# A change to a kernel

A Trainium2 kernel in raw Bass. Each change is traced through the code before it is run; then its result is given, and at the end why.

## The inputs

From the reference program:

~~~python
D_MODEL = 1024
BATCH = 1
SEQ = 128
DEPTH = 2
DEC_BATCH = 1
DEC_SEQ = 128
PAST_LEN = 128
GRID_W = 64
MIX_WIDTH = D_MODEL
HEAD_DIM = 64
ATT_WIDTH = MIX_WIDTH // 2
N_ATT_HEADS = ATT_WIDTH // HEAD_DIM
N_KV_HEADS = N_ATT_HEADS // 4
ML_WIDTH = MIX_WIDTH - ATT_WIDTH
N_ML_HEADS = 4
ML_HEAD_DIM = ML_WIDTH // N_ML_HEADS
MLSTM_CHUNK = 64
Q_BLOCK = 128
ROPE_BASE = 10000.0
N_EXPERTS = 16
N_EXPERT_GROUPS = 4
EXPERTS_PER_GROUP = N_EXPERTS // N_EXPERT_GROUPS
TOP_K = 2
D_EXPERT = 512
EPS = 1e-6
IN_WIDTHS = (ATT_WIDTH, N_KV_HEADS * HEAD_DIM, N_KV_HEADS * HEAD_DIM,
             ML_WIDTH, ML_WIDTH, ML_WIDTH, ML_WIDTH, 2 * N_ML_HEADS, 2 * N_ML_HEADS)
D_IN = sum(IN_WIDTHS)
kernel_name = 'hybrid_mlstm_gqa_grouped_moe_diffusion_step'
_drawn_inputs = setup_inputs
def setup_inputs(seed: int = 0) -> dict:
    key = jax.random.key(seed)
    ks = jax.random.split(key, 26)
    nrm = lambda k, shape, s=1.0: jax.random.normal(k, shape, jnp.float32) * s
    L = DEPTH
    return {
        'x_prompt': nrm(ks[0], (BATCH, SEQ, D_MODEL)),
        'x_sample': nrm(ks[1], (DEC_BATCH, DEC_SEQ, D_MODEL)),
        'c': nrm(ks[2], (DEC_BATCH, D_MODEL)),
        'cache_k': nrm(ks[3], (DEC_BATCH, L, PAST_LEN, N_KV_HEADS, HEAD_DIM)),
        'cache_v': nrm(ks[4], (DEC_BATCH, L, PAST_LEN, N_KV_HEADS, HEAD_DIM)),
        'state_C': nrm(ks[5], (DEC_BATCH, L, 2, N_ML_HEADS, ML_HEAD_DIM, ML_HEAD_DIM), 0.3),
        'state_n': nrm(ks[6], (DEC_BATCH, L, 2, N_ML_HEADS, ML_HEAD_DIM), 0.3),
        'state_m': nrm(ks[7], (DEC_BATCH, L, 2, N_ML_HEADS), 0.5),
        'c_ctx': nrm(ks[8], (D_MODEL,)),
        'w_mod': nrm(ks[9], (L, D_MODEL, 6 * D_MODEL), 0.5 * D_MODEL ** -0.5),
        'b_mod': nrm(ks[10], (L, 6 * D_MODEL), 0.02),
        'g_mix': 1.0 + nrm(ks[11], (L, D_MODEL), 0.1),
        'g_ffn': 1.0 + nrm(ks[12], (L, D_MODEL), 0.1),
        'w_in': nrm(ks[13], (L, D_MODEL, D_IN), D_MODEL ** -0.5),
        'b_igate': nrm(ks[14], (L, 2, N_ML_HEADS), 0.1),
        'b_fgate': jnp.linspace(3.0, 6.0, N_ML_HEADS, dtype=jnp.float32) + nrm(ks[15], (L, 2, N_ML_HEADS), 0.1),
        'g_q': 1.0 + nrm(ks[16], (L, HEAD_DIM), 0.1),
        'g_k': 1.0 + nrm(ks[17], (L, HEAD_DIM), 0.1),
        'g_mh': 1.0 + nrm(ks[18], (L, ML_WIDTH), 0.1),
        'w_out': nrm(ks[19], (L, MIX_WIDTH, D_MODEL), MIX_WIDTH ** -0.5),
        'w_router': nrm(ks[20], (D_MODEL, N_EXPERTS), D_MODEL ** -0.5),
        'b_router': nrm(ks[21], (N_EXPERTS,), 0.01),
        'w_e_gate': nrm(ks[22], (L, N_EXPERTS, D_MODEL, D_EXPERT), D_MODEL ** -0.5),
        'w_e_up': nrm(ks[23], (L, N_EXPERTS, D_MODEL, D_EXPERT), D_MODEL ** -0.5),
        'w_e_down': nrm(ks[24], (L, N_EXPERTS, D_EXPERT, D_MODEL), D_EXPERT ** -0.5),
    }
def setup_inputs(seed=0):
    import zlib
    import numpy as np
    out = dict(_drawn_inputs(seed))
    spreads = {}
    factors = {'g_q': 5.595, 'state_m': 2.681}
    for name, (base, spread) in spreads.items():
        noise = np.random.default_rng([zlib.crc32(name.encode()), seed]).standard_normal(out[name].shape)
        drawn = base * np.exp(spread * noise) if base else spread * noise
        out[name] = __import__('jax').numpy.asarray(drawn.astype(out[name].dtype))
    for name, factor in factors.items():
        out[name] = (out[name] * factor).astype(out[name].dtype)
    return out
~~~

## The kernel

This version passes the check below. Parts that the changes do not touch are left out, as marked.

~~~python
from collections import deque
from contextlib import ExitStack
import numpy as np
import concourse.bass as bass
from concourse import mybir
F32 = mybir.dt.float32
I32 = mybir.dt.int32
BF16 = mybir.dt.bfloat16
ALU = mybir.AluOpType
ACT = mybir.ActivationFunctionType
AX_X = mybir.AxisListType.X
P = 128
D = 1024
KD = D // P
DEPTH = 2
NB = 2
TOK = NB * P
GRID_W = 64
HD = 64
NQ = 8
NKV = 2
MH = 4
MD = 128
ML = MH * MD
E = 16
# ... lines 26 to 30 left out
SLOTS = 32
PLACES = NB * SLOTS
PAIRS = E // 2
QUADS = E // 4
# ... lines 35 to 50 left out
ROW_LOADS, GATE_LOADS, SMALL_LOADS, LAYER_LOADS, STATE_OUTS = 5, 7, 6, 3, 4
# ... lines 52 to 93 left out
def bank_plan():
# ... lines 95 to 97 left out
    def put(key, bank, signalled=True):
        plan[key] = (bank, uses[bank], fulls[bank])
        uses[bank] += 1
        fulls[bank] += signalled
# ... lines 102 to 108 left out
    for l in range(DEPTH):
# ... lines 110 to 161 left out
        for b in range(NB):
            put((("logits", b), l), 4 + b)
        turn("router")
# ... lines 165 to 181 stand in the diff
        for i in range(4):
            put((("y", i), l), 4 + i)
    for r in range(4):
# ... lines 185 to 188 left out
def weight_plan():
# ... lines 190 to 192 left out
    def put(key):
        slot = order.popleft()
        plan[key] = (slot, uses.get(slot, 0), last.get(slot))
        uses[slot] = uses.get(slot, 0) + 1
        last[slot] = key
        order.append(slot)
# ... lines 199 to 203 left out
    for l in range(DEPTH):
# ... lines 205 to 219 left out
        for p in range(PAIRS):
# ... lines 221 to 224 left out
def build(nc, t):
    banks, weights = bank_plan(), weight_plan()
    with ExitStack() as ctx:
        def sem(name):
            return ctx.enter_context(nc.semaphore(name))
        def sb(name, shape, dt=F32, where=ctx):
            return where.enter_context(nc.sbuf_tensor(name, shape, dt))
# ... lines 232 to 236 left out
        xT = sb("xT", [P, KD, TOK])
# ... lines 238 to 241 left out
        wg = sb("wg", [P, DEPTH * KD * NG + 16])
        wr = sb("wr", [P, KD, E])
        gbc = sb("gbc", [64, DEPTH, 2])
# ... lines 245 to 262 stand in the diff
        count_i = sb("count_i", [P, DEPTH], I32)
        hT = sb("hT", [P, KD, TOK])
        ident = cst[:, C_ID:C_ID + P]
        keep = cst[:, C_KEEP:C_KEEP + 2 * P].rearrange("p (d t) -> p d t", d=2)
        with ExitStack() as mixer:
            work = sb("work", [P, NB * MH * 2 * (MD + 1)], where=mixer)
# ... lines 269 to 271 left out
            kw = sb("kw", [P, 2, MH, MD], where=mixer)
            mv = sb("mv", [P, NB, MH, MD + 1], where=mixer)
# ... lines 274 to 276 left out
            kT0 = sb("kT0", [P, NKV, P], where=mixer)
            kT1 = sb("kT1", [P, NKV, 2 * P], where=mixer)
# ... lines 279 to 282 left out
        sq = work[:, 0:KD * TOK].rearrange("p (k t) -> p k t", k=KD)
# ... lines 284 to 287 left out
        Cn = qk[:, :, :].rearrange("p b n -> p (b n)")[:, 0:8 * (MD + 1)].rearrange("p (g e) -> p g e", g=8)
# ... lines 289 to 292 left out
        on = qkr[:, :, 0:NQ * HD]
        inter_s = hT.ap().rearrange("p k t -> p (k t)")[:, MH * TOK:MH * TOK + 6 * (MD + 1)].rearrange("p (n d e) -> p n d e", n=3, d=2)
        with ExitStack() as experts:
            over = sb("over", [P, KD * WB], where=experts)
            lists = sb("lists", [P, KD, TOK], where=experts)
            xe = sb("xe", [P, KD, 4 * PLACES], where=experts)
# ... lines 299 to 301 left out
            beside = sb("beside", [P, len(BESIDE), KD * WB], where=experts)
        ex = exhid[:, 0:F]
        hid = exhid[:, F:2 * F].rearrange("p (k q) -> p k q", k=KF)
# ... lines 305 to 310 stand in the diff
        gpick = lists[:, 4:8, :].rearrange("p k t -> p (k t)").rearrange("p (q b c) -> p q b c", q=QUADS, b=NB)
        hidT = ex[:, :].rearrange("p (k c) -> p k c", k=KF)
        scat = lists[:, 4:8, :]
        early = ye[:, :, :].rearrange("p b d -> p (b d)")
        awr = early[:, 0:(KD * NB + 1) * E]
        lr = early[:, 512:512 + TOK]
        cmpa = early[:, 768:768 + P].rearrange("p (n i j) -> p n i j", i=4, j=4)
        late = lists[:, 0:4, :].rearrange("p k t -> p (k t)")
        spick, sgate = (late[:, c:c + PLACES].rearrange("p (b c) -> p b c", b=NB) for c in (0, PLACES))
        sscat = late[0:PLACES, 128:128 + P]
        shid = late[:, 384:384 + KF * PLACES].rearrange("p (k c) -> p k c", k=KF)
# ... lines 322 to 335 left out
        layer_in, state_out = sem("layer_in"), sem("state_out")
        names = ("ones_set cond_exp cond_silu mod_ready square_a square_v xr_ready h_a h_v h_p gate_plus awr_ready sdot_ready log1p scan_diff scan_exp "
                 "decay_exp decay_ready qk_sq qk_ssq qk_rstd qk_ready score_max kw_ready "
                 "head_rstd ml_ready head_sum part_ready c0_ready logit_max logit_exp mask_ready pick_ready gates_ready "
                 "gpick_ready silu_exp silu_step gated_ready").split()
        (ones_set, cond_exp, cond_silu, mod_ready, square_a, square_v, xr_ready, h_a, h_v, h_p, gate_plus, awr_ready, sdot_ready, log1p, scan_diff, scan_exp,
         decay_exp, decay_ready, qk_sq, qk_ssq, qk_rstd, qk_ready, score_max, kw_ready,
         head_rstd, ml_ready, head_sum, part_ready, c0_ready, logit_max, logit_exp, mask_ready, pick_ready, gates_ready,
# ... lines 344 to 353 left out
        def full(eng, key):
            bank, _, n = banks[key]
            eng.wait_ge(bank_full[bank], n + 1)
            return ps[bank]
        def taken(eng, *keys):
            for key in keys:
                bank, n, _ = banks[key]
                eng.wait_ge(bank_read[bank], n + 1)
        def free(key):
            return bank_read[banks[key][0]]
# ... lines 364 to 377 left out
        def largest(eng, l):
            taken(eng, ("count", l))
            return eng.value_load(count_i[0:1, l:l + 1], min_val=0, max_val=TOK)
# ... lines 381 to 385 left out
        def turned(p):
            return p % 2 if p < PAIRS - 2 else 0
        def out_rows(p):
            if p < PAIRS - 2:
# ... lines 390 to 393 left out
        def squares_before(l, which):
# ... lines 395 to 403 left out
        def _(sp):
# ... lines 405 to 410 left out
            def expert_read(l, p, i):
                if i in (0, 2):
                    sp.wait_ge(first_read, 2 * PAIRS * l + 2 * p + i // 2 + 1)
# ... lines 414 to 471 left out
            for l in range(DEPTH):
# ... lines 473 to 484 left out
                for p in range(PAIRS):
                    parts = 2 if p == PAIRS - 1 else 1
                    for i, w in enumerate(blocks):
# ... lines 488 to 490 left out
                        if last is None or last[1] < l:
                            if slot in BESIDE:
                                full(sp, ("o01", l))
                            elif slot == OVER:
                                full(sp, (("mlT", 1), l))
                                sp.wait_ge(state_out, 16 * STATE_OUTS * (l + 1))
# ... lines 497 to 505 left out
                for j in range(2):
                    slot = weights["expert", l, PAIRS - 1, 4 + j][0]
                    sp.dma_start(slot_space(slot).rearrange("p (k n) -> p k n", k=KF)[:, KF // 2:KF, :],
                                 w_down[l, 2 * PAIRS - 2 + j, :, KF // 2:KF, :]).then_inc(last_half, 16)
# ... lines 510 to 527 left out
        def _(pe):
            def begin(key):
                bank, n, _ = banks[key]
                if n > 0:
                    pe.wait_ge(bank_read[bank], n)
                return ps[bank]
            def done(key, ins):
                ins.then_inc(bank_full[banks[key][0]], 1)
# ... lines 536 to 632 left out
            def warm(key, n, width=512):
                begin(key)
                for _ in range(n):
                    pe.matmul(ps[banks[key][0]][:, 0:width], zeros[:, :].broadcast_to([P, P]), zeros[:, :].broadcast_to([P, width]), start=True, stop=True)
# ... lines 637 to 677 left out
            for l in range(DEPTH):
# ... lines 679 to 919 left out
                for h in range(MH):
                    bank = begin((("C", h), l))
                    for d in range(2):
                        mm = pe.matmul(bank[:, d * (MD + 1):(d + 1) * (MD + 1)], kw[:, d, h, :], mv[:, 0, h, :],
# ... lines 924 to 928 left out
                done(("nT", l), pe.transpose(bank[0:8, 0:P], Cn[:, :, MD], ident))
# ... lines 930 to 935 left out
                for b in range(NB):
                    bank = begin((("mlT", b), l))
                    pe.wait_ge(ml_ready, NB * l + b + 1)
                    for h in range(MH):
                        mm = pe.transpose(bank[:, h * P:(h + 1) * P], og[:, b, h * MD:(h + 1) * MD], ident)
# ... lines 941 to 943 left out
                for i in range(4):
                    w = landed(("out", l, i // 2)).rearrange("p (k n) -> p k n", k=KD)
                    bank = begin((("mix", i), l))
                    for j in range(2):
                        c = (2 * (i % 2) + j) * P
                        for k in range(KD):
                            if i == 0 and j == 0 and k == MH:
                                taken(pe, (("mlT", 0), l), (("mlT", 1), l))
                            mm = pe.matmul(bank[:, j * TOK:(j + 1) * TOK], w[:, k, c:c + P], cat[:, k, :],
# ... lines 953 to 979 left out
                else:
                    warm((("tok", 0), l), 9)
# ... lines 982 to 996 left out
                else:
                    warm((("tok", 1), l), 4)
# ... lines 999 to 1002 left out
                pe.matmul(bank[:, 0:E], keep[:, 0, :], m[0], start=True, stop=True)
                done(("pos", l), pe.matmul(bank[:, E:2 * E], keep[:, 0, :], m[1], start=True, stop=True))
# ... lines 1005 to 1020 stand in the diff
                    for part in range(2):
# ... lines 1022 to 1032 stand in the diff
                    done(key, mm)
                def turn_hidden(p):
                    taken(pe, (("up", p), l))
# ... lines 1036 to 1040 left out
                def down(p):
                    w = [landed(("expert", l, p, 4 + j)).rearrange("p (k n) -> p k n", k=KF) for j in range(2)]
                    taken(pe, (("turn", p), l))
                    for part in range(2 if p == PAIRS - 1 else 1):
                        ks = range(2 * part, 2 * part + 2) if p == PAIRS - 1 else range(KF)
                        if part == 1:
                            pe.wait_ge(last_half, 32 * (l + 1))
                        for half in range(2):
                            key = (("down", p, half), l)
                            bank = begin(key) if part == 0 else ps[banks[key][0]]
                            for k in ks:
                                for g in range(4):
                                    j, b = g % 2, (g // 2 + turned(p)) % 2
                                    c = j * PLACES + b * SLOTS
# ... lines 1055 to 1060 left out
                def scatter_quad(q, lo, hi):
                    for dj in range(lo, hi):
                        if dj % 4 == 0:
                            taken(pe, (("down", 2 * q + 1, dj // 4), l))
                        for b in range(NB):
                            pe.matmul(sums(b, dj), ye[:, b, dj * P:(dj + 1) * P], scat[:, q, b * P:(b + 1) * P],
                                      start=False, stop=False, skip_group_check=True)
                def scatter_pair(p, lo, hi):
                    for dj in range(lo, hi):
                        if dj % 4 == 0:
                            taken(pe, (("down", p, dj // 4), l))
                        for b in range(NB):
                            r = slice(PLACES * b, PLACES * b + PLACES)
                            mm = pe.matmul(sums(b, dj), ye[r, p % 2, dj * P:(dj + 1) * P], scat[r, p // 2, p % 2 * P:(p % 2 + 1) * P],
                                           start=False, stop=False, skip_group_check=True)
                            if p == PAIRS - 1 and dj % 4 == 3:
                                done((("y", 2 * b + dj // 4), l), mm)
                def scatter_maps():
                    pe.wait_ge(gpick_ready, l + 1)
                    for q in range(QUADS):
                        bank = begin((("scat", q), l))
                        for b in range(NB):
                            if q + 1 < QUADS:
                                mm = pe.transpose(bank[:, b * P:(b + 1) * P], gpick[:, q, b, :], ident)
                            else:
                                for j in range(2):
                                    c = (j + b) % 2 * PLACES
                                    mm = pe.matmul(bank[PLACES * b:PLACES * b + PLACES, j * P:(j + 1) * P],
                                                   gpick[:, q, b, c:c + PLACES], ident, start=True, stop=True)
                        done((("scat", q), l), mm)
                def clear_sums():
                    for i in range(4):
                        taken(pe, (("scat", i), l))
                        begin((("y", i), l))
                        pe.matmul(ps[4 + i][:, :], zeros[:, :].broadcast_to([P, P]), zeros[:, :].broadcast_to([P, 512]), start=True, stop=False,
                                  skip_group_check=True)
# ... lines 1097 to 1103 stand in the diff
                        scatter_maps()
                    elif p == PAIRS - 1:
                        scatter_pair(p - 1, 0, 4)
# ... lines 1107 to 1127 stand in the diff
                done(("count", l), mm)
                for p in range(PAIRS):
                    pair(p)
                def spill(e, c):
                    n = SPILLS * e + c + 1
                    pe.wait_ge(spill_pick[l], n)
                    for k in range(KD):
                        for b in range(NB):
                            at = k * PLACES + b * SLOTS
                            pe.matmul(ps[0][:, at:at + SLOTS], htok[:, b, k, :], spick[:, b, :], start=True, stop=True)
# ... lines 1138 to 1142 left out
                    for u in range(2):
                        w = spill_weights(u).rearrange("p (k n) -> p k n", k=KD)
                        for k in range(KD):
                            mm = pe.matmul(ps[2 + u][0:PLACES, :], xe[:, k // 4, (k % 4) * PLACES:(k % 4 + 1) * PLACES], w[:, k, :],
# ... lines 1147 to 1149 left out
                    for k in range(KF):
                        mm = pe.matmul(ps[1][:, k * PLACES:(k + 1) * PLACES], hid[0:PLACES, k, :], ident[0:PLACES, 0:PLACES],
# ... lines 1152 to 1155 left out
                    for half in range(2):
                        for k in range(KF):
                            mm = pe.matmul(ps[half][0:PLACES, :], shid[:, k, :], w[:, k, half * 512:(half + 1) * 512],
# ... lines 1159 to 1167 left out
                with pe.If(limit[0] > SLOTS):
                    taken(pe, (("down", PAIRS - 1, 0), l), (("down", PAIRS - 1, 1), l))
# ... lines 1170 to 1172 left out
                scatter_pair(PAIRS - 1, 0, KD)
# ... lines 1174 to 1181 left out
        def _(act):
# ... lines 1183 to 1192 left out
            for r in range(4):
                b, half = r // 2, r % 2
                bank = full(act, ("x", r))
                act.activation(xT[:, 4 * half:4 * half + 4, b * P:(b + 1) * P], bank[:, :].rearrange("p (k t) -> p k t", k=4),
                               ACT.Copy).then_inc(free(("x", r)), 1)
            act.wait_ge(eps_set, 1)
            def section_row(l, s):
                key = ("modrow", l, s)
                bank = full(act, key)
                act.activation(mod_row(l, s), bank[:, 0:section_slots(l, s) * P], ACT.Copy).then_inc(free(key), 1)
# ... lines 1203 to 1213 left out
            def part_in(l, b):
                key = (("ssq1part", b), l)
                bank = full(act, key)
                act.activation(rstd[:, b * P:(b + 1) * P], bank[:, 0:P], ACT.Copy).then_inc(free(key), 1)
            def root(key, bank, c, copies):
                step(act.activation(rstd[:, c], bank, ACT.Ln, scale=1.0 / (copies * D), bias=eps[:, :]))
                act.activation(rstd[:, c], rstd[:, c], ACT.Exp, scale=-0.5).then_inc(free(key), 1)
# ... lines 1221 to 1226 left out
            def modulate(l, which, square, b, ks):
                for k in ks:
                    act.activation((h2 if which else hT)[:, k, b * P:(b + 1) * P], square[:, k, b * P:(b + 1) * P], ACT.Identity,
                                   scale=amp[:, l % 2, which, k, b:b + 1],
                                   bias=modc[:, l % 2, 3 * KD * which + k, b:b + 1]).then_inc(h_a, 1)
            for l in range(DEPTH):
                if l > 0:
                    act.wait_ge(state_out, 16 * STATE_OUTS * l)
# ... lines 1235 to 1261 left out
                for b in range(NB):
                    key = (("mk", b), l)
                    bank = full(act, key)
                    act.activation(mk[:, b, :], bank[:, :], ACT.Copy, scale=float(MD) ** -0.5).then_inc(free(key), 1)
                key = ("gates", l)
                bank = full(act, key)
                act.activation(gl, bank[:, 0:TOK], ACT.Copy).then_inc(free(key), 1)
# ... lines 1269 to 1284 left out
                for b in range(NB):
                    key = (("mv", b), l)
                    bank = full(act, key)
                    act.activation(mv[:, b, :, 0:MD], bank[:, :].rearrange("p (h e) -> p h e", h=MH), ACT.Copy).then_inc(free(key), 1)
                for b in range(NB):
                    key = (("aq", b), l)
                    bank = full(act, key)
                    act.activation(qk[:, b, 0:NQ * HD], bank[:, :], ACT.Copy).then_inc(free(key), 1)
# ... lines 1293 to 1298 left out
                power(qk_r[:, :, :], qk_r[:, :, :], HD).then_inc(qk_rstd, 1)
# ... lines 1300 to 1304 left out
                for b in range(NB):
                    key = (("mkT", b), l)
                    bank = full(act, key)
                    act.activation(mkT[:, b, :, :].rearrange("p h t -> p (h t)"), bank[:, :], ACT.Copy).then_inc(free(key), 1)
                for b in (1, 0):
                    key = (f"qT{b}", l)
                    bank = full(act, key)
                    act.activation(qT[:, b, :, :].rearrange("p h t -> p (h t)"), bank[:, :], ACT.Copy).then_inc(free(key), 1)
                def exponent(i):
# ... lines 1314 to 1316 left out
                    for j, n in enumerate(heads_of(i)):
                        width = 512 // len(heads_of(i))
                        c = j * width
                        ins = act.activation(prob[:, i * 512 + c:i * 512 + c + width], bank[:, c:c + width], ACT.Exp,
                                             bias=peaks[:, int(i < 4), n:n + 1])
                    ins.then_inc(free(key), 1)
                def spread(key, dst):
                    bank = full(act, key)
                    act.activation(dst, bank[:, :], ACT.Copy).then_inc(free(key), 1)
                for h in range(MH):
                    key = (("num", 0, h), l)
                    bank = full(act, key)
                    act.activation(num[:, 0, h, :, :].rearrange("p d e -> p (d e)"), bank[:, 0:2 * (MD + 1)],
                                   ACT.Copy).then_inc(free(key), 1)
                def carry(h):
# ... lines 1332 to 1335 left out
                    for d in range(2):
                        ins = act.activation(inter_s[:, h % 3, d, :], bank[:, d * (MD + 1):(d + 1) * (MD + 1)], ACT.Copy,
                                             scale=qc[:, 1, 1, d * MH + h:d * MH + h + 1])
# ... lines 1339 to 1350 left out
                for b in range(NB):
                    act.wait_ge(head_sum, NB * l + b + 1)
                    for h in range(MH):
                        note(act.activation(num[:, b, h, 0, 0:MD], mqT[:, b, h, :], ACT.Square, accum_out=hr[:, b, h:h + 1]))
                settle()
                power(hr[:, :, :], hr[:, :, :], MD).then_inc(head_rstd, 1)
                act.wait_ge(kv_out, 32 * (l + 1))
                for h in range(MH):
                    key = (("C", h), l)
                    bank = full(act, key)
                    act.activation(Cn.rearrange("p (d h) e -> p d h e", d=2)[:, :, h, :],
                                   bank[:, 0:2 * (MD + 1)].rearrange("p (d e) -> p d e", d=2), ACT.Copy).then_inc(free(key), 1)
                for b in (1, 0):
                    key = (f"oT{b}", l)
                    bank = full(act, key)
                    act.activation(cat[:, 0:4, b * P:(b + 1) * P], bank[:, :].rearrange("p (k t) -> p k t", k=4),
                                   ACT.Copy).then_inc(free(key), 1)
                key = (("mlT", 0), l)
                bank = full(act, key)
                for h in range(MH):
                    ins = act.activation(cat[:, MH + h, 0:P], bank[:, h * P:(h + 1) * P], ACT.Copy,
# ... lines 1372 to 1388 left out
                def token_copy(i):
                    key = (("tok", i), l)
                    bank = full(act, key)
                    act.activation(htok[:, i // 2, :, 64 * (i % 2):64 * (i % 2) + 64],
                                   bank[:, :].rearrange("p (k q) -> p k q", k=KD), ACT.Copy).then_inc(free(key), 1)
                token_copy(0)
                section_row(*last_section(l))
                act.wait_ge(xr_ready, XR_STEPS * l + 7)
# ... lines 1397 to 1411 stand in the diff
                        for i in (0, 2):
                            key = (("scat", i), l)
# ... lines 1414 to 1431 stand in the diff
                        count = largest(act, l)
                with act.If(count > SLOTS):
                    with act.Fori(1, SPILLS * E + 1) as n:
                        act.wait_ge(spill_hidden[l], n)
                        act.activation(ex[0:PLACES, :], ps[2][0:PLACES, :], ACT.Exp, scale=-1.0).then_inc(spill_exp[l], 1)
            taken(act, ("modcol", *last_section(DEPTH - 1)))
            for half in range(2):
                key = (("y", 2 + half), DEPTH - 1)
                bank = full(act, key)
                for j in range(4):
                    dj = 4 * half + j
                    ins = act.activation(gated[:, dj, :], bank[:, j * P:(j + 1) * P], ACT.Copy,
                                         scale=modc[:, (DEPTH - 1) % 2, 5 * KD + dj, 1:2])
                ins.then_inc(gated_ready, 1)
            for r in (0, 1, 3):
                c = slice(r % 2 * 512, r % 2 * 512 + 512)
                bank = full(act, ("out", r))
                act.activation(otok[:, r // 2, c], bank[:, :], ACT.Copy).then_inc(free(("out", r)), 1)
        @block.vector
        def _(dve):
            note, settle, step = stepper(dve, dve_step)
# ... lines 1453 to 1460 stand in the diff
            dve.wait_ge(cond_exp, 1)
            step(dve.tensor_scalar(conde, conde, 1.0, None, ALU.add))
# ... lines 1463 to 1469 left out
            def modulation_columns(l, s):
# ... lines 1471 to 1482 left out
                if s in (0, 2):
                    which, scale, g = (0, KD, A_GMIX) if s == 0 else (1, 4 * KD, A_GFFN)
                    dve.scalar_tensor_tensor(amp[:, l % 2, which, :, :], modc[:, l % 2, scale:scale + KD, :], 1.0,
# ... lines 1486 to 1498 left out
            def scaled(square, b, lo, hi):
                c = slice(b * P, (b + 1) * P)
                dve.tensor_tensor(square[:, lo:hi, c], xT[:, lo:hi, c], repeat(rstd[:, c], hi - lo), ALU.mult).then_inc(xr_ready, 1)
# ... lines 1502 to 1531 left out
            def residual(l, name, gate, which=range(4)):
                for i in which:
                    key = ((name, i), l)
                    bank = full(dve, key)
                    for j in range(2):
                        for b in range(NB):
                            x = xT[:, 2 * i + j, b * P:(b + 1) * P]
                            c = j * TOK + b * P
# ... lines 1540 to 1551 left out
                    ins.then_inc(free(key), 1)
            for l in range(DEPTH):
                if l > 0:
# ... lines 1555 to 1560 stand in the diff
                        dve.wait_ge(slot_landed[slot], 16 * (n + 1))
                        w = slot_space(slot).rearrange("p (k n) -> p k n", k=2)
                        for b in range(NB):
# ... lines 1564 to 1574 left out
                if l == 0:
                    dve.wait_ge(gate_in, 16 * GATE_LOADS)
                    dve.wait_ge(small_in, 16 * SMALL_LOADS)
                    step(dve.tensor_scalar(gqk[:, :, 0, :], gqk[:, :, 0, :], HD ** -0.5, None, ALU.mult))
# ... lines 1579 to 1613 left out
                dve.tensor_copy(qc[:, :, :, :].rearrange("p b q (d h) -> p (b q) d h", d=2),
                                bank[:, :].rearrange("p (n d c) -> p n d c", n=8, d=2)[:, :, :, 0:MH]).then_inc(free(key), 1)
                taken(dve, key)
                def gaps(d):
                    for i in range(2):
                        key = (("mrow", d, i), l)
                        bank = full(dve, key)
                        for j in range(2):
                            for b in range(NB):
                                h, c = 2 * i + j, j * TOK + b * P
                                ins = dve.tensor_scalar(W[:, d, h, b, :], bank[:, c:c + P], qc[:, b, 0, d * MH + h:d * MH + h + 1],
# ... lines 1625 to 1628 left out
                for b in range(NB):
                    key = (("akv", b), l)
                    bank = full(dve, key)
                    dve.tensor_copy(qk[:, b, NQ * HD:], bank[:, 0:NKV * HD])
                    dve.tensor_copy(vx[:, b, :, 0:HD], bank[:, NKV * HD:2 * NKV * HD].rearrange("p (g d) -> p g d", g=NKV))\
                        .then_inc(free(key), 1)
                gaps(1)
                for b in range(NB):
                    dve.wait_ge(qk_sq, NB * l + b + 1)
                    ins = dve.tensor_reduce(qk_r[:, b, :], qkr[:, b, :].rearrange("p (h d) -> p h d", d=HD), AX_X, ALU.add)
                ins.then_inc(qk_ssq, 1)
                dve.wait_ge(qk_rstd, l + 1)
                for b in range(NB):
                    heads = qkr[:, b, :].rearrange("p (h d) -> p h d", d=HD)
                    note(dve.tensor_tensor(heads, qk[:, b, :].rearrange("p (h d) -> p h d", d=HD),
# ... lines 1644 to 1703 left out
                def attended(b):
                    for g in range(NKV):
                        key = (f"o{b}{g}", l)
                        o = full(dve, key)[:, 0:4 * (HD + 1)].rearrange("p (n d) -> p n d", n=4)
                        share = shares[:, b, 4 * g:4 * g + 4]
                        step(dve.reciprocal(share, o[:, :, HD]))
                        dve.tensor_tensor(on[:, b, 4 * g * HD:4 * (g + 1) * HD].rearrange("p (n d) -> p n d", n=4), o[:, :, 0:HD],
                                          per_col(share, HD), ALU.mult).then_inc(free(key), 1)
                dve.wait_ge(layer_in, 16 * LAYER_LOADS * (l + 1))
                dve.tensor_copy(C0[:, :, MD:MD + 1], cols[:, l, A_N0:ROWS_L].unsqueeze(2)).then_inc(c0_ready, 1)
# ... lines 1714 to 1740 left out
                for b in range(NB):
                    dve.tensor_tensor(o[b], o[b], per_col(hr[:, b, :], MD), ALU.mult).then_inc(ml_ready, 1)
                key = ("nT", l)
                bank = full(dve, key)
                dve.tensor_copy(nst[:, :], bank[0:8, 0:P]).then_inc(free(key), 1)
# ... lines 1746 to 1797 left out
                for b in range(NB):
                    key = (("logits", b), l)
                    bank, c = full(dve, key), slice(b * P, (b + 1) * P)
                    dve.tensor_tensor(lr[:, c], bank[:, 0:P], rstd[:, c], ALU.mult).then_inc(free(key), 1)
# ... lines 1802 to 1834 left out
                ins.then_inc(free(key), 1)
                taken(dve, key)
                def chosen(lo, hi):
# ... lines 1838 to 1852 stand in the diff
                step(dve.tensor_reduce(r(R_X, 8, 9), bank[:, 0:2 * E], AX_X, ALU.max))
                dve.tensor_copy(count_i[:, l:l + 1], r(R_X, 8, 9)).then_inc(free(key), 1)
                def pair(p):
                    n = 3 * PAIRS * l
                    dve.wait_ge(silu_exp, p + (PAIRS * l + 1))
                    dve.tensor_scalar(ex[:, :], ex[:, :], 1.0, None, ALU.add).then_inc(silu_step, 1)
                    dve.wait_ge(silu_step, 3 * p + (n + 1))
                    dve.reciprocal(ex[:, :], ex[:, :]).then_inc(silu_step, 1)
                    dve.wait_ge(silu_step, 3 * p + (n + 2))
# ... lines 1862 to 1867 stand in the diff
                    if p == 0:
                        for i in (1, 3):
# ... lines 1870 to 1875 stand in the diff
                        ins = dve.tensor_copy(ye[r, plane, 512:1024], bank[r, :])
                    ins.then_inc(free(key), 1)
                for p in range(PAIRS):
                    pair(p)
                    if p == 1:
                        count = largest(dve, l)
                def spill(e, c):
# ... lines 1883 to 1896 left out
                    dve.tensor_copy(xe[:, 0:2, :].rearrange("p k c -> p (k c)"), ps[0][:, :]).then_inc(spill_silu[l], 1)
                    dve.tensor_copy(sscat, ps[1][0:PLACES, 0:P]).then_inc(spill_in[l], 1)
                    some = ex[0:PLACES, :]
# ... lines 1900 to 1904 left out
                    dve.tensor_tensor(some, ps[2][0:PLACES, :], some, ALU.mult).then_inc(spill_silu[l], 1)
                    dve.wait_ge(spill_silu[l], m + 5)
                    dve.tensor_tensor(hid[0:PLACES, :, :].rearrange("p k q -> p q k"), ps[3][0:PLACES, :].rearrange("p (q k) -> p q k", k=KF),
                                      some.rearrange("p (q k) -> p q k", k=KF), ALU.mult).then_inc(spill_act[l], 1)
                    dve.wait_ge(spill_turned[l], n)
                    dve.tensor_copy(shid[:, :, :].rearrange("p k c -> p (k c)"), ps[1][:, 0:KF * PLACES]).then_inc(spill_cols[l], 1)
                    dve.wait_ge(spill_down[l], n)
                    dve.tensor_copy(ye[0:PLACES, 0, 0:512], ps[0][0:PLACES, :]).then_inc(spill_silu[l], 1)
                    dve.tensor_copy(ye[0:PLACES, 0, 512:1024], ps[1][0:PLACES, :]).then_inc(spill_back[l], 1)
                with dve.If(count > SLOTS):
# ... lines 1915 to 1926 left out
        def _(pool):
            def layer_loads(l):
                pool.dma_start(C0[:, :, 0:MD], t["state_C"][0, l].rearrange("a h d e -> d (a h) e")).then_inc(layer_in, 16)
                pool.dma_start(ck[:, :], t["cache_k"][0, l].rearrange("s g d -> s (g d)")).then_inc(layer_in, 16)
                pool.dma_start(cv[:, :, 0:HD], t["cache_v"][0, l]).then_inc(layer_in, 16)
# ... lines 1932 to 1934 left out
            def pool_keys(l):
                pool.wait_ge(qk_ready, NB * l + 1)
                pool.dma_start(t["new_cache_k"][0, l].rearrange("s g d -> s (g d)"), qkr[:, 0, NQ * HD:]).then_inc(kv_out, 16)
                pool.dma_start(t["new_cache_v"][0, l], vx[:, 0, :, 0:HD]).then_inc(kv_out, 16)
# ... lines 1939 to 1943 left out
            for d in range(2):
                for i, name in enumerate(("b_igate", "b_fgate")):
# ... lines 1946 to 1955 left out
            for l in range(DEPTH):
# ... lines 1957 to 1971 left out
                for d in range(2):
                    pool.tensor_tensor(kw[:, d, :, :], mk[:, 0, :].rearrange("p (h e) -> p h e", h=MH),
                                       per_col(qc[:, 0, 3, d * MH:(d + 1) * MH], MD), ALU.mult).then_inc(kw_ready, 1)
                for d in range(2):
                    pool.dma_start(t["new_state_m"][0, l, d, :].unsqueeze(1), mnew[32 * d:32 * d + MH, l:l + 1]).then_inc(state_out, 16)
                taken(pool, (("C", MH - 1), l))
                pool.dma_start(t["new_state_C"][0, l].rearrange("a h d e -> d (a h) e"), Cn[:, :, 0:MD]).then_inc(state_out, 16)
                taken(pool, ("nT", l))
                pool.dma_start(t["new_state_n"][0, l].rearrange("a h c -> (a h) c"), nst[:, :]).then_inc(state_out, 16)
                pool.wait_ge(state_out, 16 * STATE_OUTS * (l + 1))
# ... lines 1982 to 1989 left out
                pool.wait_ge(pick_ready, 2 * l + 2)
# ... lines 1991 to 2027 left out
~~~

## The check

Each version is built for the chip and then run in the instruction-level simulator with its race detector on. The run must end, and the outputs must be finite and agree with the reference within bounds. A version can fail by a data race, a semaphore race, a deadlock, NaN or inf, wrong values, a read of memory that it has not written, or a refusal by the build. The simulator fills memory that was never written with NaN and refuses most reads of bytes that still belong to an earlier tile.

## Change 1, to the kernel above

~~~diff
--- before.py
+++ after.py
@@ -165,17 +165,17 @@
         for i in range(4):
             turn(("tok", i))
         put(("pos", l), 6)
-        put(("count", l), 5)
-        for i, bank in enumerate((0, 3, 1, 2)):
-            put((("gather", 0, i), l), bank)
+        for k in range(KD):
+            put((("gather", 0, k), l), (0, 3, 4, 5)[k % 4])
+        put(("count", l), 6)
         for i in range(4):
             put((("scat", i), l), 4 + i)
         for pair in range(PAIRS):
             put((("gate", pair), l), 1)
             put((("up", pair), l), 2)
-            if pair % 2 == 1 and pair < PAIRS - 1:
-                for i in range(4):
-                    put((("gather", pair // 2 + 1, i), l), i % 2)
+            if pair == PAIRS // 2 - 1:
+                for k in range(KD):
+                    put((("gather", 1, k), l), k % 2)
             put((("turn", pair), l), 3)
             put((("down", pair, 0), l), 3)
             put((("down", pair, 1), l), 2)
@@ -245,18 +245,23 @@
         gqk = sb("gqk", [P, DEPTH, 2, HD])
         brt = sb("brt", [P, E])
         m0 = sb("m0", [64, DEPTH, NB])
-        C0 = sb("C0", [P, 2 * MH, MD + 1])
-        ck = sb("ck", [P, NKV * HD])
-        cv = sb("cv", [P, NKV, HD + 1])
-        vx = sb("vx", [P, NB, NKV, HD + 1])
-        rstd = sb("rstd", [P, TOK])
-        qc = sb("qc", [P, NB, 4, 8])
-        qk_r = sb("qk_r", [P, NB, NQ + NKV])
-        peaks = sb("peaks", [P, NB, NQ])
+        small = sb("small", [P, KD * 4 * PLACES])
+        took = [0]
+        def share(n):
+            took[0] += n
+            return small[:, took[0] - n:took[0]]
+        C0 = share(2 * MH * (MD + 1)).rearrange("p (g e) -> p g e", g=2 * MH)
+        ck = share(NKV * HD)
+        cv = share(NKV * (HD + 1)).rearrange("p (g d) -> p g d", g=NKV)
+        vx = share(NB * NKV * (HD + 1)).rearrange("p (b g d) -> p b g d", b=NB, g=NKV)
+        rstd = share(TOK)
+        qc = share(NB * 4 * 8).rearrange("p (b q g) -> p b q g", b=NB, q=4)
+        qk_r = share(NB * (NQ + NKV)).rearrange("p (b h) -> p b h", b=NB)
+        peaks = share(NB * NQ).rearrange("p (b h) -> p b h", b=NB)
+        hr = share(NB * MH).rearrange("p (b h) -> p b h", b=NB)
+        nst = share(P)[0:8, :]
         shares = sb("shares", [P, NB, NQ])
         dn = sb("dn", [P, NB, MH, 2])
-        hr = sb("hr", [P, NB, MH])
-        nst = sb("nst", [8, P])
         mnew = sb("mnew", [64, DEPTH])
         sdot = sb("sdot", [NB, E])
         zeros = sb("zeros", [P, 1], BF16)
@@ -305,6 +310,7 @@
         latesum = (exhid[:, :], ye[:, 1, :])
         latelone = rt[:, 0:2, :].rearrange("p i n -> p (i n)")
         sq2 = xe
+        places = (xe, small[:, :].rearrange("p (k c) -> p k c", k=KD))
         h2 = lists
         htok = hT.ap().rearrange("p k t -> p (k t)").rearrange("p (b k c) -> p b k c", b=NB, k=KD)
         pick = lists[:, 0:4, :].rearrange("p k t -> p (k t)").rearrange("p (b e c) -> p b e c", b=NB, e=E)
@@ -1005,16 +1011,14 @@
                 token_rows(2)
                 section_columns(*fill)
                 token_rows(3)
-                warm((("scat", 0), l), 3)
-                def gather(q, *which):
-                    for i in which:
-                        bank = begin((("gather", q, i), l))
-                        for k in range(2):
-                            for b in range(NB):
-                                c = b * TOK + k * P
-                                mm = pe.matmul(bank[:, c:c + P], htok[:, b, 2 * i + k, :],
-                                               pick[:, b, 4 * q:4 * q + 4, :].rearrange("p e c -> p (e c)"), start=True, stop=True)
-                        done((("gather", q, i), l), mm)
+                warm((("gather", 0, 2), l), 3)
+                def gather(h, *which):
+                    for k in which:
+                        bank = begin((("gather", h, k), l))
+                        for b in range(NB):
+                            mm = pe.matmul(bank[:, b * 2 * P:(b + 1) * 2 * P], htok[:, b, k, :],
+                                           pick[:, b, 8 * h:8 * h + 8, :].rearrange("p e c -> p (e c)"), start=True, stop=True)
+                        done((("gather", h, k), l), mm)
                 def into_hidden(p, u):
                     key = ((("gate", "up")[u], p), l)
                     bank = begin(key)
@@ -1022,11 +1026,11 @@
                         w = landed(("expert", l, p, 2 * u + part)).rearrange("p (j k n) -> p j k n", j=2, k=KD // 2)
                         for i in range(KD // 2):
                             k = KD // 2 * part + i
-                            if p % 2 == 0 and u == 0 and k % 2 == 0:
-                                taken(pe, (("gather", p // 2, k // 2), l))
+                            if p % 4 == 0 and u == 0:
+                                taken(pe, (("gather", p // 4, k), l))
                             for j in range(2):
                                 c = (p % 2 * 2 + j) * PLACES
-                                mm = pe.matmul(bank[PLACES * j:PLACES * j + PLACES, :], xe[:, k, c:c + PLACES], w[:, j, i, :],
+                                mm = pe.matmul(bank[PLACES * j:PLACES * j + PLACES, :], places[p // 2 % 2][:, k, c:c + PLACES], w[:, j, i, :],
                                                start=(k == 0), stop=(k == KD - 1))
                         if part == 0:
                             mm.then_inc(first_read, 1)
@@ -1097,7 +1101,7 @@
                 limit = []
                 def pair(p):
                     q = p // 2
-                    refill = p % 2 == 1 and q + 1 < QUADS
+                    refill = p == PAIRS // 2 - 1
                     into_hidden(p, 0)
                     into_hidden(p, 1)
                     if p == 0:
@@ -1107,21 +1111,21 @@
                     elif p % 2 == 0:
                         scatter_quad(q - 1, 0, 4)
                     if refill:
-                        gather(q + 1, 0, 1)
+                        gather(1, 0, 1, 2, 3)
                     turn_hidden(p)
                     if p == PAIRS - 1:
                         scatter_pair(p - 1, 4, KD)
                     elif p % 2 == 0 and p > 0:
                         scatter_quad(q - 1, 4, KD)
                     if refill:
-                        gather(q + 1, 2, 3)
+                        gather(1, 4, 5, 6, 7)
                     if p == 0:
                         clear_sums()
                         limit.append(largest(pe, l))
                     down(p)
                 pe.wait_ge(pick_ready, 2 * l + 1)
                 taken(pe, *[(("tok", i), l) for i in range(4)])
-                gather(0, 0, 1, 2, 3)
+                gather(0, *range(KD))
                 bank = begin(("count", l))
                 for b in range(NB):
                     mm = pe.matmul(bank[:, b * E:(b + 1) * E], ones[:, :], m[b], start=True, stop=True)
@@ -1397,15 +1401,15 @@
                 modulate(l, 1, sq2, 1, (6, 7))
                 token_copy(2)
                 token_copy(3)
-                def pick_out(q, *which):
-                    for i in which:
-                        key = (("gather", q, i), l)
-                        bank = full(act, key)
-                        act.activation(xe[:, 2 * i:2 * i + 2, :].rearrange("p k (e b s) -> p b (k e) s", e=4, b=NB),
-                                       bank[:, :].rearrange("p (b n s) -> p b n s", b=NB, n=8), ACT.Copy).then_inc(free(key), 1)
+                def pick_out(h, *which):
+                    for k in which:
+                        key = (("gather", h, k), l)
+                        bank = full(act, key)[:, :].rearrange("p (b q e s) -> p q b e s", b=NB, q=2, e=4)
+                        for q in range(2):
+                            ins = act.activation(places[q][:, k, :].rearrange("p (e b s) -> p b e s", e=4, b=NB), bank[:, q], ACT.Copy)
+                        ins.then_inc(free(key), 1)
                 def pair(p):
-                    q, a = p // 2, p % 2
-                    refill = a == 1 and q + 1 < QUADS
+                    refill = p == PAIRS // 2 - 1
                     bank = full(act, (("gate", p), l))
                     act.activation(ex[:, :], bank[:, :], ACT.Exp, scale=-1.0).then_inc(silu_exp, 1)
                     if p == 0:
@@ -1414,18 +1418,19 @@
                             bank = full(act, key)
                             act.activation(scat[:, i, :], bank[:, 0:TOK], ACT.Copy).then_inc(free(key), 1)
                     if refill:
-                        pick_out(q + 1, 0, 1)
+                        pick_out(1, 0, 2)
                     key = (("turn", p), l)
                     bank = full(act, key)
                     act.activation(ex[:, :], bank[:, :], ACT.Copy).then_inc(free(key), 1)
                     if refill:
-                        pick_out(q + 1, 2, 3)
+                        pick_out(1, 4, 6)
                     key = (("down", p, 0), l)
                     bank = full(act, key)
                     for r, plane in out_rows(p):
                         ins = act.activation(ye[r, plane, 0:512], bank[r, :], ACT.Copy)
                     ins.then_inc(free(key), 1)
-                pick_out(0, 0, 1, 2, 3)
+                act.wait_ge(state_out, 16 * STATE_OUTS * (l + 1))
+                pick_out(0, 0, 2, 4, 6)
                 for p in range(PAIRS):
                     pair(p)
                     if p == 1:
@@ -1453,8 +1458,6 @@
             dve.memset(ones[:, :], 1.0).then_inc(ones_set, 1)
             dve.memset(zeros[:, :], 0.0).then_inc(ones_set, 1)
             dve.memset(eps[:, :], EPS).then_inc(eps_set, 1)
-            dve.memset(vx[:, :, :, HD:], 1.0)
-            dve.memset(cv[:, :, HD:], 1.0)
             dve.memset(gbc[:, :, :], 0.0)
             dve.memset(wg[:, DEPTH * KD * NG:], 0.0).then_inc(ones_set, 1)
             dve.memset(m0[:, :, :], 0.0).then_inc(m0_clear, 1)
@@ -1555,6 +1558,8 @@
                     dve.wait_ge(state_out, 16 * STATE_OUTS * l)
                 normalise(l)
                 dve.memset(mv[:, :, :, MD:MD + 1], 1.0)
+                dve.memset(vx[:, :, :, HD:], 1.0)
+                dve.memset(cv[:, :, HD:], 1.0)
                 def section_sums(l, s, which):
                     for k in which:
                         slot, n, _ = weights["mod", l, s, k // 2]
@@ -1838,15 +1843,24 @@
                     iota = cst[:, C_IOTA:C_IOTA + SLOTS].unsqueeze(1).unsqueeze(1).broadcast_to([P, NB, hi - lo, SLOTS])
                     return dve.tensor_tensor(pick[:, :, lo:hi, :], iota, per_col(beb(R_POS)[:, :, lo:hi], SLOTS), ALU.is_equal)
                 full(dve, (("tok", 2), l))
-                chosen(0, 4).then_inc(pick_ready, 1)
+                chosen(0, 8).then_inc(pick_ready, 1)
                 key = (("tok", 1), l)
                 bank = full(dve, key)
                 dve.tensor_copy(htok[:, 0, :, 64:128], bank[:, :].rearrange("p (k q) -> p k q", k=KD)).then_inc(free(key), 1)
-                chosen(4, E).then_inc(pick_ready, 1)
+                chosen(8, E).then_inc(pick_ready, 1)
                 step(dve.tensor_tensor(r(R_W), r(R_E), r(R_MASK), ALU.mult))
                 step(dve.tensor_reduce(r(R_X, 6, 8), beb(R_W), AX_X, ALU.add))
                 step(dve.reciprocal(r(R_X, 6, 8), r(R_X, 6, 8)))
                 dve.tensor_tensor(beb(R_G), beb(R_W), per_col(r(R_X, 6, 8), E), ALU.mult).then_inc(gates_ready, 1)
+                def pick_out(h, *which):
+                    for k in which:
+                        key = (("gather", h, k), l)
+                        bank = full(dve, key)[:, :].rearrange("p (b q e s) -> p q b e s", b=NB, q=2, e=4)
+                        for q in range(2):
+                            ins = dve.tensor_copy(places[q][:, k, :].rearrange("p (e b s) -> p b e s", e=4, b=NB), bank[:, q])
+                        ins.then_inc(free(key), 1)
+                dve.wait_ge(state_out, 16 * STATE_OUTS * (l + 1))
+                pick_out(0, 1, 3, 5, 7)
                 modulation_columns(*last_section(l))
                 key = ("count", l)
                 bank = full(dve, key)
@@ -1862,6 +1876,7 @@
                     dve.tensor_tensor(ex[:, :], full(dve, (("gate", p), l))[:, :], ex[:, :], ALU.mult).then_inc(silu_step, 1)
                     dve.wait_ge(silu_step, 3 * p + (n + 3))
                     dve.sem_inc(free((("gate", p), l)), 1)
+                    refill = p == PAIRS // 2 - 1
                     key = (("up", p), l)
                     bank = full(dve, key)
                     dve.tensor_tensor(hid[:, :, :].rearrange("p k q -> p (k q)"), bank[:, :], ex[:, :], ALU.mult).then_inc(free(key), 1)
@@ -1870,6 +1885,8 @@
                             key = (("scat", i), l)
                             bank = full(dve, key)
                             dve.tensor_copy(scat[:, i, :], bank[:, 0:TOK]).then_inc(free(key), 1)
+                    if refill:
+                        pick_out(1, 1, 3, 5, 7)
                     key = (("down", p, 1), l)
                     bank = full(dve, key)
                     for r, plane in out_rows(p):
~~~

### Trace

1. The diff, in order.
- Bank plan: gather becomes 2 halves of KD=8 entries; half 0 in banks 0,3,4,5,0,3,4,5; count moves from bank 5 to 6; half 1 sits after up 3, in banks 0 and 1 alternately.
- Buffers: C0, ck, cv, vx, rstd, qc, qk_r, peaks, hr and nst become views of one `small`.
- `places = (xe, small)`.
- PE: `gather(h, *which)`, the waits of `into_hidden`, `refill` at p=3 only, `gather(0, *range(KD))`, the warm key.
- ACT: `pick_out` takes even k, behind a new state_out wait.
- DVE: the ones memsets of vx and cv move into the layer; `chosen` splits at 8; a new `pick_out` takes odd k.

2. Does `small` hold its views? It has 8*4*64 = 2048 words. The shares are 1032+128+130+260+256+64+20+16+8+128 = 2042. They fit with 6 words over. The old tensors held the same 2042 words, so growth is at most 24 bytes. `nst = share(P)[0:8, :]` keeps partitions 0 to 7. Each view is sliced by dimension in the printed lines, and each rearrange splits the free dimension only, which the Trainium skill's SBUF page requires.

3. Do the layouts agree? One gather writes `bank[:, b * 2 * P:(b + 1) * 2 * P]`: 2 × 256 = 512 fp32, one bank. Columns are (b, e of 8, s), read as "(b q e s)" with q=2, e=4. The destination is "(e b s)" of a 256-wide row. `into_hidden` reads `places[p // 2 % 2][:, k, c:c + PLACES]` with c=(p%2*2+j)*64. Pair 0 is quad 0, half 0, q 0; pair 2 is q 1; pair 5 is quad 2, half 1, q 0; pair 7 is quad 3, half 1, q 1. All agree. The copies are partition plus three dimensions, from PSUM to SBUF in fp32, on ACT and DVE, both of which may read PSUM.

4. Does the first round of banks advance? PE fills k=0..3 in banks 0,3,4,5; k=4 waits for ACT's read of k=0, k=5 for DVE's of k=1, k=6 for ACT's of k=2, k=7 for DVE's of k=3. ACT takes 0,2,4,6 and DVE 1,3,5,7, so each engine needs only earlier PE work. Then count in bank 6 follows pos, and scat takes 4 to 7 in plan order. The warm moves to key ("gather", 0, 2), still bank 4, and its `begin` waits for that bank's earlier uses.

5. DVE now waits for gathers before `modulation_columns(*last_section(l))`. Could a gather's `begin` need that modcol bank freed? It would deadlock if modcol were last in 0, 3, 4 or 5. The modcol `put` lies in left-out lines. The printed warm in bank 4 was meant to run before that read, which suggests another bank but settles only part. Open.

6. Second round at p=3. PE: gate 3, up 3, gathers 0 to 3, turn, gathers 4 to 7, down. Gather k=1 uses bank 1 after gate 3, freed by `dve.sem_inc(free((("gate", p), l)), 1)`. k=2 waits for ACT's k=0, k=3 for DVE's k=1. DVE takes up first, then 1,3,5,7; ACT takes 0,2, then turn, then 4,6. Turn needs only up and bank 3's earlier reads, so it does not depend on odd gathers being read beyond k=1 (for k=3). k=4 waits for k=2, k=5 for k=3, k=6 for k=4, k=7 for k=5. Gate 4 in bank 1 waits for k=7. No cycle.

7. Are xe and `small` overwritten while PE reads them? Pair 3 reads places[1]; both halves of `into_hidden(3, ...)` precede gather(1) on PE, and the tensor page states that matmuls complete in program order. ACT and DVE write after `full`. Pair 4 waits at `if p % 4 == 0 and u == 0:` for all eight k, and pairs 5 to 7 follow on PE. Closed by `full` and that wait.

8. `chosen(0, 8)` overwrites lists[0:4], where h2 lived, after `full(dve, (("tok", 2), l))`. Is token row 3 still reading? The old `chosen(4, E)` wrote experts 4 to 7 with nothing stronger than that same wait, since `full` of tok 1 is earlier on PE. The bytes and the ordering are unchanged in kind; the PE reads of token_rows are left out, but experts 4 to 7 gain no earlier permission than they had.

9. gather(0) waits `pick_ready, 2 * l + 1`, now experts 0 to 7: exactly what it reads. gather(1) reads 8 to 15 at p=3. `scatter_maps` at p=0 waits gpick_ready, which Pool reaches after `pool.wait_ge(pick_ready, 2 * l + 2)`. The PE value load of count, written by DVE after `chosen(8, E)`, gives the order as well.

10. Old contents of `small` in the same layer. nst and vx are read by DMAs. Both engines wait `state_out, 16 * STATE_OUTS * (l + 1)`, which covers nst. The vx DMA counts on kv_out, and ACT waits kv_out before C, C precedes the state_C DMA, and that raises state_out; so DVE is behind it too. PE's reads of C0, ck, cv and vx precede the gathers. rstd is read by DVE for `lr` before `chosen`. qc and hr on ACT precede its C copy; Pool's qc read gives kw, which C needs. Closed.

11. sq2 is xe as well. Its readers make h2, which the token transposes need before any gather, so the DVE write into xe is behind them.

12. Moved ones. In layer 0 and 1 DVE writes vx and cv ones after `normalise(l)`, before the akv copies whose signals PE needs. For l=1, normalise follows the residual of y, and y follows pair 7's matmuls, so PE is past places[1]. `part_in` writing rstd sits behind the same y. The cv loads cover 0:HD, disjoint from the ones column.

13. Remaining writer: `layer_loads(1)` fills C0, ck and cv by DMA. Its call is in left-out Pool lines. If issued during layer 0's experts it would overwrite places[1] under pairs 2, 3, 6 and 7, a race. The diff adds no wait on Pool. No printed line places the call, so this is a risk and not a finding.

14. Weighing: capacity, layout, bank turns and the reuse inside a layer all close. The riskiest new access is the copy into `small`; in the layer it is closed by the state_out wait, and across layers only partly by printed lines. The open points are Pool's prefetch, which would be a race, and modcol's bank, which would be a deadlock. The forecast is a pass, with a data race as the main alternative.

Verdict before the run: it passes the check (chance of passing: 62 in 100).

### Result

The version passed the check. It also gave the right result on a Trainium2 chip.

## Why change 1 passed

A near version deadlocked:

~~~text
DeadlockException: Deadlock detected!
simulate(): machine quiescent with 35 timeline(s) still parked — deadlock:
  core 0 I-131: parked on SemWait { wait: SyncWait { sync_type: semaphore, id: 205, ant_name: Some("first_read"), wait_mode: sem_ge_imm, wait_value: Some(1), wait_reg: None }, receive_overhead_ns: 0 }
  core 0 I-1439: parked on SemWait { wait: SyncWait { sync_type: semaphore, id: 112, ant_name: Some("bank_read4"), wait_mode: sem_ge_imm, wait_value: Some(14), wait_reg: None }, receive_overhead_ns: 29 }
[cut]
~~~

From that version to this one:

~~~diff
--- before.py
+++ after.py
@@ -1012,5 +1012,5 @@
                 section_columns(*fill)
                 token_rows(3)
-                warm((("scat", 0), l), 3)
+                warm((("gather", 0, 2), l), 3)
                 def gather(h, *which):
                     for k in which:
~~~

The easiest place to break is PE's warm-up just before the first gathers. `begin` waits until `bank_read` reaches the number of uses planned earlier for that bank. The new plan puts `("gather", 0, 2)` and `("gather", 0, 6)` in bank 4 ahead of `("scat", 0)`. Their uses are n, n+1 and n+2.

The near version kept `warm((("scat", 0), l), 3)`, so PE waits for n+2 reads of bank 4. Two of those are reads of gathers that PE issues only after the warm-up, and PE's instructions go in order. No gather is issued, so ACT, which reads gathers 2 and 6, never makes those reads.

The message fits: I-1439 waits for `bank_read4` to reach 14, likely this `begin` in layer 0, since I-131 waits for `first_read` 1, which only `into_hidden` of pair 0 raises. The message does not name the engine.

With `warm((("gather", 0, 2), l), 3)` the wait is two lower, 12 by this count, and asks only for readers of older work. The warm-up then overwrites a bank that gather 2 fills next with `start=True`. Before the change no gather used bank 4, so the scat key was safe. The rule comes from the code's plan and `begin`; the message confirms it.

The trace in hindsight. Step 4 touched the deciding line: the warm-up is "still bank 4, and its begin waits for that bank's earlier uses". It did not set the two keys side by side, whose counts differ by two, so the hazard that the new key avoids went unstated.

Steps 5 and 13 left doubts open on left-out lines: the bank of modcol, and where Pool calls `layer_loads(1)`. The result settles both for the simulator: no deadlock, and no race reported. The chip run gave the right result, which is not a proof of ordering.

Steps 8, 11 and 12 also lean on left-out lines: the reads of token rows, the h2 readers, and `normalise`.

To carry over. When a bank plan gains uses ahead of a key, recheck every early `begin` or warm-up on that key: it must not wait for reads of work that the same engine issues later.
